# Running the first pw1 pair of the conformer convolution on split (hi/lo) weights and activations, with the FFN-to-conformer handoff rescheduled

A Trainium2 kernel in raw Bass, reviewed for correctness before it was run.

## The reference

~~~python
import jax, jax.numpy as jnp
from jax import lax
import numpy as np
D_MODEL = 2048
BATCH = 1
SEQ = 256
DEPTH = 2
N_MIXERS = 2
HEAD_DIM = 128
N_QK_HEADS = D_MODEL // HEAD_DIM
N_V_HEADS = 2 * N_QK_HEADS
QK_DIM = N_QK_HEADS * HEAD_DIM
V_DIM = N_V_HEADS * HEAD_DIM
GDN_CONV_DIM = 2 * QK_DIM + V_DIM
GDN_PROJ_DIM = GDN_CONV_DIM + V_DIM + 4 * N_V_HEADS
SHORT_CONV_WIDTH = 5
CHUNK = 64
CONF_WIDTH = 31
FFN_HIDDEN = (8 * D_MODEL + 3 * 256 - 1) // (3 * 256) * 256
N_GDN_LAYERS = (DEPTH + 1) // 2
N_CONF_LAYERS = DEPTH // 2
RMS_EPS = 1e-6
LN_EPS = 1e-5
L2_EPS = 1e-6
kernel_name = "hybrid_gdn_conformer_encoder"
def rmsnorm(x, w):
    xf = x.astype(jnp.float32)
    y = xf * lax.rsqrt(jnp.mean(xf * xf, axis=-1, keepdims=True) + RMS_EPS)
    return (y * w.astype(jnp.float32)).astype(x.dtype)
def layernorm(x, w, b):
    xf = x.astype(jnp.float32)
    mu = jnp.mean(xf, axis=-1, keepdims=True)
    xc = xf - mu
    y = xc * lax.rsqrt(jnp.mean(xc * xc, axis=-1, keepdims=True) + LN_EPS)
    return (y * w.astype(jnp.float32) + b.astype(jnp.float32)).astype(x.dtype)
def l2norm(x):
    return x * lax.rsqrt(jnp.sum(x * x, axis=-1, keepdims=True) + L2_EPS)
def depthwise_conv(x, w):
    K = w.shape[0]
    return lax.conv_general_dilated(
        x, w[:, None, :].astype(x.dtype), window_strides=(1,),
        padding=[(K // 2, K - 1 - K // 2)],
        dimension_numbers=('NWC', 'WIO', 'NWC'),
        feature_group_count=x.shape[-1])
def chunk_gated_delta_rule(q, k, v, g, beta):
    B, T, H, DK = q.shape
    DV = v.shape[-1]
    N = T // CHUNK
    def chunks(t):
        t = t.reshape((B, N, CHUNK, H) + t.shape[3:])
        return t.transpose((1, 0, 3, 2) + tuple(range(4, t.ndim)))
    q = chunks(q) * (DK ** -0.5)
    k = chunks(k)
    v = chunks(v)
    beta = chunks(beta)
    g = jnp.cumsum(chunks(g), axis=-1)
    idx = jnp.arange(CHUNK)
    incl = idx[:, None] >= idx[None, :]
    strict = idx[:, None] > idx[None, :]
    decay = jnp.exp(jnp.where(incl, g[..., :, None] - g[..., None, :], -jnp.inf))
    k_beta = k * beta[..., None]
    lower = jnp.where(strict, jnp.einsum('nbhid,nbhjd->nbhij', k_beta, k) * decay, 0.0)
    eye = jnp.eye(CHUNK, dtype=lower.dtype)
    rhs = jnp.concatenate([v * beta[..., None], k_beta * jnp.exp(g)[..., None]], axis=-1)
    sol = lax.linalg.triangular_solve(eye + lower, rhs, left_side=True, lower=True)
    u, w = sol[..., :DV], sol[..., DV:]
    a_qk = jnp.einsum('nbhid,nbhjd->nbhij', q, k) * decay
    q_g = q * jnp.exp(g)[..., None]
    g_last = g[..., -1:]
    k_tail = k * jnp.exp(g_last - g)[..., None]
    chunk_decay = jnp.exp(g_last)[..., None]
    def step(S, xs):
        u_i, w_i, a_i, qg_i, kt_i, cd_i = xs
        v_new = u_i - jnp.einsum('bhcd,bhde->bhce', w_i, S)
        o_i = jnp.einsum('bhcd,bhde->bhce', qg_i, S) + jnp.einsum('bhij,bhje->bhie', a_i, v_new)
        S = S * cd_i + jnp.einsum('bhcd,bhce->bhde', kt_i, v_new)
        return S, o_i
    S0 = jnp.zeros((B, H, DK, DV), jnp.float32)
    _, o = lax.scan(step, S0, (u, w, a_qk, q_g, k_tail, chunk_decay))
    return o.transpose(1, 0, 3, 2, 4).reshape(B, T, H, DV)
def gated_deltanet(h, in_w, conv_w, A_log, dt_bias, norm_w, out_w):
    B, T, _ = h.shape
    proj = h @ in_w
    qkv = proj[..., :GDN_CONV_DIM]
    z = proj[..., GDN_CONV_DIM:GDN_CONV_DIM + V_DIM]
    ba = proj[..., GDN_CONV_DIM + V_DIM:].astype(jnp.float32).reshape(B, T, 2, 2, N_V_HEADS)
    qkv = jax.nn.silu(depthwise_conv(qkv, conv_w)).astype(jnp.float32)
    q = qkv[..., :QK_DIM].reshape(B, T, N_QK_HEADS, HEAD_DIM)
    k = qkv[..., QK_DIM:2 * QK_DIM].reshape(B, T, N_QK_HEADS, HEAD_DIM)
    v = qkv[..., 2 * QK_DIM:].reshape(B, T, N_V_HEADS, HEAD_DIM)
    rep = N_V_HEADS // N_QK_HEADS
    q = jnp.repeat(l2norm(q), rep, axis=2)
    k = jnp.repeat(l2norm(k), rep, axis=2)
    beta = jax.nn.sigmoid(ba[:, :, 0])
    g = -jnp.exp(A_log.astype(jnp.float32)) * jax.nn.softplus(ba[:, :, 1] + dt_bias.astype(jnp.float32))
    o_f = chunk_gated_delta_rule(q, k, v, g[:, :, 0], beta[:, :, 0])
    flip = lambda t: jnp.flip(t, axis=1)
    o_b = flip(chunk_gated_delta_rule(flip(q), flip(k), flip(v), flip(g[:, :, 1]), flip(beta[:, :, 1])))
    o = o_f + o_b
    o = rmsnorm(o, norm_w) * jax.nn.silu(z.astype(jnp.float32).reshape(B, T, N_V_HEADS, HEAD_DIM))
    return o.reshape(B, T, V_DIM).astype(h.dtype) @ out_w
def conformer_conv(h, pw1_w, pw1_b, dw_w, dw_b, ln_w, ln_b, pw2_w, pw2_b):
    u = h @ pw1_w + pw1_b
    a, gate = jnp.split(u, 2, axis=-1)
    u = a * jax.nn.sigmoid(gate)
    u = depthwise_conv(u, dw_w) + dw_b
    u = jax.nn.silu(layernorm(u, ln_w, ln_b))
    return u @ pw2_w + pw2_b
def swiglu(h, in_w, out_w):
    gu = h @ in_w
    gate, up = jnp.split(gu, 2, axis=-1)
    return (jax.nn.silu(gate) * up) @ out_w
def setup_inputs(seed: int = 0) -> dict:
    key = jax.random.key(seed)
    ks = iter(jax.random.split(key, 32))
    f32 = jnp.float32
    nrm = lambda shape, s: jax.random.normal(next(ks), shape, f32) * s
    D = D_MODEL
    dt = jnp.exp(jax.random.uniform(next(ks), (N_GDN_LAYERS, 2, N_V_HEADS), f32,
                                    float(np.log(1e-3)), float(np.log(1e-1))))
    return {
        "x": nrm((BATCH, SEQ, D), 1.0),
        "c": nrm((BATCH, D), 1.0),
        "ada_w": nrm((DEPTH, D, 6 * D), 0.5 * D ** -0.5),
        "ada_b": nrm((DEPTH, 6 * D), 0.02),
        "norm_w": 1.0 + nrm((DEPTH, 4, D), 0.1),
        "gdn_in_w": nrm((N_GDN_LAYERS, D, GDN_PROJ_DIM), D ** -0.5),
        "gdn_conv_w": nrm((N_GDN_LAYERS, SHORT_CONV_WIDTH, GDN_CONV_DIM), SHORT_CONV_WIDTH ** -0.5),
        "gdn_A_log": jnp.log(jax.random.uniform(next(ks), (N_GDN_LAYERS, 2, N_V_HEADS), f32, 1.0, 16.0)),
        "gdn_dt_bias": dt + jnp.log(-jnp.expm1(-dt)),
        "gdn_norm_w": 1.0 + nrm((N_GDN_LAYERS, HEAD_DIM), 0.1),
        "gdn_out_w": nrm((N_GDN_LAYERS, V_DIM, D), V_DIM ** -0.5),
        "cf_pw1_w": nrm((N_CONF_LAYERS, D, 2 * D), D ** -0.5),
        "cf_pw1_b": nrm((N_CONF_LAYERS, 2 * D), 0.02),
        "cf_dw_w": nrm((N_CONF_LAYERS, CONF_WIDTH, D), CONF_WIDTH ** -0.5),
        "cf_dw_b": nrm((N_CONF_LAYERS, D), 0.02),
        "cf_ln_w": 1.0 + nrm((N_CONF_LAYERS, D), 0.1),
        "cf_ln_b": nrm((N_CONF_LAYERS, D), 0.02),
        "cf_pw2_w": nrm((N_CONF_LAYERS, D, D), D ** -0.5),
        "cf_pw2_b": nrm((N_CONF_LAYERS, D), 0.02),
        "ffn_in_w": nrm((DEPTH, D, 2 * FFN_HIDDEN), D ** -0.5),
        "ffn_out_w": nrm((DEPTH, FFN_HIDDEN, D), FFN_HIDDEN ** -0.5),
    }
def reference(x, c, ada_w, ada_b, norm_w, gdn_in_w, gdn_conv_w, gdn_A_log, gdn_dt_bias,
              gdn_norm_w, gdn_out_w, cf_pw1_w, cf_pw1_b, cf_dw_w, cf_dw_b, cf_ln_w, cf_ln_b,
              cf_pw2_w, cf_pw2_b, ffn_in_w, ffn_out_w):
    cond = jax.nn.silu(c)
    for i in range(DEPTH):
        mod = (cond @ ada_w[i] + ada_b[i])[:, None, :]
        sh1, sc1, g1, sh2, sc2, g2 = jnp.split(mod, 6, axis=-1)
        h = rmsnorm(x, norm_w[i, 0]) * (1 + sc1) + sh1
        j = i // N_MIXERS
        if i % N_MIXERS == 0:
            h = gated_deltanet(h, gdn_in_w[j], gdn_conv_w[j], gdn_A_log[j], gdn_dt_bias[j],
                               gdn_norm_w[j], gdn_out_w[j])
        else:
            h = conformer_conv(h, cf_pw1_w[j], cf_pw1_b[j], cf_dw_w[j], cf_dw_b[j],
                               cf_ln_w[j], cf_ln_b[j], cf_pw2_w[j], cf_pw2_b[j])
        x = x + (1 + g1) * rmsnorm(h, norm_w[i, 1])
        h = rmsnorm(x, norm_w[i, 2]) * (1 + sc2) + sh2
        h = swiglu(h, ffn_in_w[i], ffn_out_w[i])
        x = x + (1 + g2) * rmsnorm(h, norm_w[i, 3])
    return x
_drawn_inputs = setup_inputs
def setup_inputs(seed=0):
    import zlib
    import numpy as np
    out = dict(_drawn_inputs(seed))
    spreads = {}
    factors = {'cf_pw1_b': 5.313, 'cf_dw_b': 3.037, 'cf_ln_b': 5.366, 'cf_pw2_b': 3.136}
    for name, (base, spread) in spreads.items():
        noise = np.random.default_rng([zlib.crc32(name.encode()), seed]).standard_normal(out[name].shape)
        drawn = base * np.exp(spread * noise) if base else spread * noise
        out[name] = __import__('jax').numpy.asarray(drawn.astype(out[name].dtype))
    for name, factor in factors.items():
        out[name] = (out[name] * factor).astype(out[name].dtype)
    return out
~~~

## The kernel before

This version passed the check below.

Parts that the change does not touch are left out, as marked.

~~~python
import concourse.bass as bass
from concourse import mybir
from contextlib import ExitStack, contextmanager
P = 128
D = 2048
T = 256
TT = T // P
KC = D // P
NSL = 512
KT = 4
TILE = KT * NSL
HQ, HV = 16, 32
QKV = 2 * HQ * P + HV * P
NQKV = QKV // NSL
VD = HV * P
NZ = VD // NSL
TAPS = 5
CTAPS = 31
TAPS_V = (CTAPS // 2,) + tuple(k for k in range(CTAPS) if k != CTAPS // 2)
HID = 5632
GRP = HID // NSL
ADA_AT = (0, 1, 2, 3, 4, 5, 7, 10, 11)
NBLK = T // 32
# ... lines 24 to 42 left out
def build(nc, x_in, c_in, ada_w, ada_b, norm_w, gdn_in_w, gdn_conv_w, gdn_A_log, gdn_dt_bias,
# ... lines 44 to 46 left out
    ALU = mybir.AluOpType
    ACT = mybir.ActivationFunctionType
    AX = mybir.AxisListType.X
    ds = bass.ds
    MUL, ADD, SUB, MIN = ALU.mult, ALU.add, ALU.subtract, ALU.min
    I32 = mybir.dt.int32
    G_QKV = 0
    G_Z = G_QKV + 4 * NQKV
    G_GO = G_Z + 4 * NZ
# ... lines 56 to 59 left out
    S_QKV = 0
    S_Z = S_QKV + NQKV
    S_GO = S_Z + NZ
# ... lines 63 to 67 left out
    with stack:
        def sb(name, shape, dt=F32, at=stack):
            return at.enter_context(nc.sbuf_tensor(name, shape, dt))
        def sem(name):
            return stack.enter_context(nc.semaphore(name))
        def dram(name, shape):
            return nc.dram_tensor(name, shape, F32, kind="Internal").ap()
# ... lines 75 to 95 left out
        NV_NORM, NV_ADAB, NV_C, NV_CONV, NV_DW, NV_CF = 0, 128, 320, 336, 656, 1152
# ... lines 97 to 176 left out
        BIASED = (0, 1)
# ... lines 178 to 229 left out
        psg = stack.enter_context(nc.psum_tensor("psg", [P, 2, TT, NSL], F32))
        pst = stack.enter_context(nc.psum_tensor("pst", [P, 4, T], F32))
        psn = stack.enter_context(nc.psum_tensor("psn", [P, 4, T], F32))
# ... lines 233 to 295 left out
        c_land, skk_land = sem("c_land"), sem("skk_land")
        c_init = sem("c_init")
        c_v = sem("c_v")
        c_s = sem("c_s")
        c_p = sem("c_p")
        rows_out, rr_out = sem("rows_out"), sem("rr_out")
        s_land = sem("s_land")
        inv_out0, inv_out = sem("inv_out0"), sem("inv_out")
        qk_land, v_land, z_land = (sem(n) for n in ("qk_land", "v_land", "z_land"))
        rr_land = [sem(f"rr_land{i}") for i in range(2)]
        om_done = sem("om_done")
        fold_ok, part_done = sem("fold_ok"), sem("part_done")
        inv_land = [sem(f"inv_land{i}") for i in range(3)]
        kq_done = sem("kq_done")
        ex_done = sem("ex_done")
        d0_done, d1_done = sem("d0_done"), sem("d1_done")
        la_done = sem("la_done")
        aq_done = sem("aq_done")
        w_done, wt_done, t_done, t64_done = (sem(n) for n in ("w_done", "wt_done", "t_done", "t64_done"))
        rv_done = sem("rv_done")
        u0_done, u1_done, uc0_done, uc1_done = (sem(n) for n in ("u0_done", "u1_done", "uc0_done", "uc1_done"))
        oc_ok = sem("oc_ok")
        x_done, r2_done = sem("x_done"), sem("r2_done")
        tn_done, tn_ok, y2_done, y2_ok = (sem(n) for n in ("tn_done", "tn_ok", "y2_done", "y2_ok"))
        t2_done, t128_ok = sem("t2_done"), sem("t128_ok")
# ... lines 321 to 330 left out
        C_G, C_ROWT, C_ROWS, C_SUB, C_DEC = 5, 13, 14, 17, 21
        C_INV = C_DEC + 2 * 31 + 2
        C_TRI, C_SINV, C_CONST = 5, 7, 10
        block = stack.enter_context(nc.Block())
        def first(d):
            return slice(64 * d, 64 * d + 64)
        def second(d):
# ... lines 338 to 342 left out
        QUADS = ((0, 0), (1, 0), (0, 64), (1, 64))
        def invert(count, js):
            work = sinv[:, :]
            for j in js:
# ... lines 347 to 354 left out
                count.inc(nc.vector.tensor_tensor(to, to, tmp, ADD))
        def rows4(w, r0, n0):
            return w[ds(r0, KT * P), ds(n0, NSL)].rearrange("(j p) n -> p j n", p=P)
        def tile4(ap):
            return ap.rearrange("p (j n) -> p j n", n=NSL)
        GO_ORDER = (0, 1, 2, 4, 5, 3, 6, 7)
# ... lines 361 to 369 left out
        def _(sp):
            def load_w(g, slot, src, dst=None, unsplit=0, raw=False):
                if raw:
                    sp.wait_ge(w_used, g - 3)
                elif not isinstance(g, int) or g >= 4:
                    sp.wait_ge(w_lo, g - 3 - unsplit)
                sp.dma_start(tile4(wraw[:, slot, :]) if dst is None else dst, src).then_inc(w_land[slot], 16)
            def load_ada(a, ring, flat, k):
# ... lines 378 to 380 left out
                if not isinstance(a, int) or a >= 2:
                    sp.wait_ge(a_used, a - 1)
                sp.dma_start(ring[:, slot, :], ada_w[layer][ds(k * P, P), ds(part * D, D)]).then_inc(a_land[slot], 16)
            load_ada.slot = 0
            def load_ada0(a):
# ... lines 386 to 451 left out
            def go_raw(j):
                sp.dma_start(tile4(wraw[:, (G_GO + j) % 4, :]), rows4(gdn_out, j * KT * P, 0)).then_inc(w_land[(G_GO + j) % 4], 16)
            def core_loads(s):
                if s + 2 < HQ:
# ... lines 456 to 528 left out
            for n in range(1, 4):
                for j in range(8):
                    if n == 1 and j < 4:
                        sp.wait_ge(w_used, G_GO + (4, 5, 7, 8)[j])
                        sp.dma_start(tile4(wraw[:, (G_GO + j) % 4, :]), rows4(gdn_out, j * KT * P, NSL)).then_inc(w_land[(G_GO + j) % 4], 16)
                    else:
                        load_w(G_GO + 8 * n + j, (G_GO + j) % 4, rows4(gdn_out, j * KT * P, n * NSL), unsplit=8)
                    for m in GO_ADA[n, j]:
                        if m == 0:
                            sp.wait_ge(osp_lo, 8)
                        load_ada2(m)
            def load_ffn(layer, g0):
                skip = 8 + 32 * layer
                w_in, w_out, a0 = ffn_in_w[layer], ffn_out_w[layer], (80, 176)[layer]
                for j in range(8):
                    if j == 4:
                        sp.wait_ge(x_up, 2 + 4 * layer)
                        load_ada(a0, aring3, (layer, 5), 0)
                        load_ada(a0 + 1, aring3, (layer, 5), 1)
                    load_w(g0 + j, (g0 + j) % 4, rows4(w_in, (j % 4) * KT * P, (j // 4) * HID), unsplit=skip)
                    if j >= 4:
                        load_ada(a0 + j - 2, aring3, (layer, 5), j - 2)
                with sp.Fori(0, (GRP - 1) // 2) as i:
                    at = 0
                    for s in range(2):
# ... lines 554 to 563 left out
                                load_ada(a0 + 6 + 2 * i + s, aring3, (1, 5), 6 + 2 * i + s)
                            if layer == 0 and j in ADA_AT:
                                flat, k = ((1, i), at) if at < 16 else ((0, 5), 6 + 2 * i + at - 16)
                                load_ada(86 + 18 * i + at, aring3, flat, k)
                                at += 1
                for j in range(4):
                    g = g0 + 8 + 12 * (GRP - 1) + j
                    load_w(g, g % 4, rows4(w_out, (GRP - 1) * NSL, j * NSL), unsplit=skip)
            load_ffn(0, G_F0)
            for i in range(4):
                for j in range(8):
                    load_w(G_P1 + 8 * i + j, (G_P1 + j) % 4, rows4(pw1, (j % 4) * KT * P, i * NSL + (j // 4) * D),
                           unsplit=8, raw=8 * i + j >= 4)
            for j in range(4):
                load_w(G_P2 + j, (G_P2 + j) % 4, rows4(pw2, j * KT * P, 0), raw=True)
            sp.wait_ge(t_g, 4)
            sp.wait_ge(t_a, 4)
            sp.dma_start(pw2b, cf_pw2_b[0].partition_broadcast(P)).then_inc(pb_land, 16)
            with sp.Fori(1, 4) as n:
                for j in range(4):
                    load_w(G_P2 + 4 * n + j, (G_P2 + j) % 4, rows4(pw2, j * KT * P, n * NSL), unsplit=40)
            load_ffn(1, G_F1)
            for t in range(TT):
                sp.wait_ge(x_up, 7 + t)
                sp.dma_start(out[0, t * P:(t + 1) * P, :], x[:, t, :]).then_inc(out_sem, 16)
            sp.wait_ge(out_sem, 16 * TT)
        @block.tensor
        def _(pe):
            mm = nc.tensor.matmul
            def tr(dst, src):
                return nc.tensor.transpose(dst, src, ident[:, :])
            unsplit = [0]
            def tile32(g, slot, ps, a, kcs, first, last, ready):
                pe.wait_ge(w_land[slot], 4 * (g - slot) + 16)
                pe.wait_ge(*ready)
                for j, kc in enumerate(kcs):
                    for t in range(TT):
                        i = mm(ps[:, t, :], a[:, kc, t * P:(t + 1) * P], wraw[:, slot, j * NSL:(j + 1) * NSL],
                               start=first and j == 0, stop=last and j == len(kcs) - 1)
                i.then_inc(w_used, 1)
            def tile(g, slot, ps, a_hi, a_lo, kcs, first, last, width=NSL, ready=None):
                pe.wait_ge(w_hi, g + 1 - unsplit[0])
                if ready:
                    pe.wait_ge(*ready)
                for j, kc in enumerate(kcs):
                    wh = whi[:, slot, j * width:(j + 1) * width]
                    for n, a in enumerate((a_hi, a_lo)):
                        for t in range(TT):
                            mm(ps[:, t, 0:width], a[:, kc, t * P:(t + 1) * P], wh,
                               start=first and j + n == 0, stop=False)
                pe.wait_ge(w_lo, g + 1 - unsplit[0])
                for j, kc in enumerate(kcs):
                    wl = wlo[:, slot, j * width:(j + 1) * width]
# ... lines 617 to 619 left out
                i.then_inc(w_used, 1)
            def pre(n, src):
                for t in range(TT):
                    pe.wait_ge(xn_ok, TT * n + t + 1)
                    for q in range(2):
                        for j in range(4):
                            i = tr((pst, psn)[q][:, j, t * P:(t + 1) * P], src[:, t, (4 * q + j) * P:(4 * q + j + 1) * P])
                        if t == TT - 1:
                            i.then_inc(pre_tr, 1)
                if n == 2:
                    pre_rest(n, src)
            def pre_rest(n, src):
                for q in range(2, 4):
                    pe.wait_ge((hf_v, hf_s)[q % 2], 2 * n + 1)
                    for j in range(4):
                        for t in range(TT):
                            i = tr((pst, psn)[q % 2][:, j, t * P:(t + 1) * P], src[:, t, (4 * q + j) * P:(4 * q + j + 1) * P])
                    i.then_inc(pre_tr, 1)
            def fin(a_end, acc):
                pe.wait_ge(a_used, a_end)
# ... lines 640 to 647 left out
            pe.wait_ge(crow_land, 16)
            nc.tensor.transpose(psn[:, 3, 0:KC], crow, ident[0:KC, 0:KC]).then_inc(crow_tr, 1)
            pe.wait_ge(init, 4)
            pe.wait_ge(vec_land, 16 * 14)
# ... lines 652 to 659 left out
            for q in range(4):
                if q >= 2:
                    pe.wait_ge(xt_ok, q - 1)
                for j in range(4):
                    for t in range(TT):
                        i = tr((pst, psn)[q % 2][:, j, t * P:(t + 1) * P], y1[:, t, (4 * q + j) * P:(4 * q + j + 1) * P])
                i.then_inc(pre_tr, 1)
            pe.wait_ge(xt_ok, 4)
            fin(KC, aacc[:, 0, :])
# ... lines 669 to 691 left out
            def qkv_slice(s, par, lag1, lag2, after={}):
                S = S_QKV + s
# ... lines 694 to 763 left out
            def z_slice(z, par, lag1=False, lag2=None, first=False):
                S = S_Z + z
# ... lines 766 to 786 left out
            def step(s):
                par, b, e = s % 2, s - 1, s - 3
                M, A, B, C = s + 1 < HQ, s < HQ, 0 <= b < HQ, 0 <= e < HQ
# ... lines 790 to 916 left out
            def ffn(f, g0, s0, n_pre):
                def sl(S, par, g, kcs_tiles, a_hi, a_lo, ready=None, after=None):
                    pe.wait_ge(ps_read, S - 1)
                    for j, kcs in enumerate(kcs_tiles):
# ... lines 921 to 956 left out
            pre(2, y)
            def turn2(ready, src, dst, done, free):
                pe.wait_ge(*ready)
                if free:
                    pe.wait_ge(*free)
                for b in range(4):
                    for t in range(TT):
                        i = tr(dst[:, b, t * P:(t + 1) * P], src[:, t, b * P:(b + 1) * P])
                i.then_inc(done, 1)
            def pw1_pair(n, lag):
                for j in range(8):
                    if j % 4 == 0:
                        pe.wait_ge(ps_read, S_P1 + 2 * n + j // 4 - 1)
                    q = j % 4
                    tile32(G_P1 + 8 * n + j, (G_P1 + j) % 4, psg[:, (S_P1 + j // 4) % 2], h32,
                           range(4 * q, 4 * q + 4), q == 0, q == 3, ((hf_v, hf_s)[q % 2], 4 + q // 2 + 1))
                    if j == 0 and lag:
                        turn2((ps_read, S_P1 + 2 * n), ev4[:, 1], psn, t_g, (sg_ok, n - 1))
                    if j == 4:
                        turn2((ps_read, S_P1 + 2 * n + 1), ev4[:, 0], pst, t_a, (glu_ok, n))
            pw1_pair(0, False)
            with pe.Fori(1, 4) as i:
                pw1_pair(i, True)
            turn2((ps_read, S_P2), ev4[:, 1], psn, t_g, (sg_ok, 3))
            unsplit[0] = 40
            pe.wait_ge(dw_ok, 3)
            for kc in range(12):
                i = mm(psg[:, 0, 0, 0:T], ones[:, :], dwo[:, kc, :], start=kc == 0, stop=kc == 11)
            i.then_inc(ln_p, 1)
            pe.wait_ge(sg_ok, 4)
            pe.wait_ge(glu_ok, 4)
            pe.wait_ge(diag_ok, 1)
            for m, k in enumerate(TAPS_V):
                off = k - CTAPS // 2
                a, e = max(0, -off), T - max(0, off)
                for b in range(2):
                    i = mm(psn[:, 2 * b, a:e], diag[:, b, m, :], glu[:, 2 + b, a + off:e + off], start=m == 0, stop=m == CTAPS - 1)
# ... lines 994 to 1016 left out
        def _(dve):
            tt, ts, stt = nc.vector.tensor_tensor, nc.vector.tensor_scalar, nc.vector.scalar_tensor_tensor
            unsplit = [0]
            def lo(g, j):
                dve.wait_ge(w_hi, g + 1 - unsplit[0])
                tt(wlo[:, j % 2, :], wraw[:, j % 4, :], whi[:, j % 2, :].bitcast(F32), SUB).then_inc(w_lo, 1)
            def ada(a, par, ring, acc, k, first=False):
                dve.wait_ge(a_land[par], 8 * (a - 2 * KC - par) + 16)
                c = cond[:, ds(k, 1)]
# ... lines 1026 to 1030 left out
            def mod_add(n, flat):
                dve.wait_ge(a_fin, n)
                tt(mod[:, ds(flat, 1), :].rearrange("p a k -> p (a k)"), psn[:, 0, 0:KC],
                   vec[:, ds(NV_ADAB + flat * KC, KC)], ADD).then_inc(mod_ok, 1)
            def turn_parts(a_end, acc, blocks):
                dve.wait_ge(a_used, a_end)
# ... lines 1037 to 1047 left out
            def pre(n, xn, hi, lo_, hfb, mods, low0, weights=None):
                dve.wait_ge(mod_ok, mods)
                stt(aff[:, n, :], mod[:, 3 * n + 1, :], 1.0, vec[:, NV_NORM + 2 * n * KC:NV_NORM + (2 * n + 1) * KC],
                    ADD, MUL).then_inc(aff_ok, 1)
                for t in range(TT):
                    r = st[:, 2 * n, t:t + 1]
                    dve.wait_ge(rt_ok, TT * n + t + 1)
                    nc.vector.reciprocal(r, r).then_inc(rs_ok, 1)
                    dve.wait_ge(rs_ok, TT * n + t + 1)
                    ts(xn[:, t, :], x[:, t, :], r, None, MUL).then_inc(xn_ok, 1)
                dve.wait_ge(aff_ok, n + 1)
                if hi is None:
                    for q in (0, 2):
                        dve.wait_ge(pre_tr, 4 * n + q + 1)
                        for j in range(4):
                            kc = 4 * q + j
                            i = ts(hfb[:, kc, :], pst[:, j, :], aff[:, n, kc:kc + 1], mod[:, 3 * n, kc:kc + 1], MUL, ADD)
                        i.then_inc(hf_v, 1)
                    return
                def low(q):
                    dve.wait_ge((hf_v, hf_s)[q % 2], 2 * n + q // 2 + 1)
                    dve.wait_ge(pre_hi, (0, 4, 8, 8)[n] + q + 1)
                    tt(lo_[:, 4 * q:4 * q + 4, :], hfb[:, q % 2], hi[:, 4 * q:4 * q + 4, :].bitcast(F32),
                       SUB).then_inc(pre_lo, 1)
                for q in (0, 2):
                    dve.wait_ge(pre_tr, 4 * n + q + 1)
                    if q:
                        dve.wait_ge(pre_lo, low0 + 1)
                    for j in range(4):
                        kc = 4 * q + j
                        i = ts(hfb[:, 0, j, :], pst[:, j, :], aff[:, n, kc:kc + 1], mod[:, 3 * n, kc:kc + 1], MUL, ADD)
                    i.then_inc(hf_v, 1)
                    if q == 0:
                        low(0)
# ... lines 1082 to 1086 left out
            def post_col(n, j, yb, cw):
                dve.wait_ge(yq_ok, 8 * n + 2 * j + 2)
                yj = yb[:, :, j * NSL:(j + 1) * NSL]
                tt(yj, yj, cw[:, j * NSL:(j + 1) * NSL].unsqueeze(1).broadcast_to([P, TT, NSL]), MUL).then_inc(yc_ok, 1)
            def out_last(t):
                dve.wait_ge(yq_ok, 7 + t)
# ... lines 1093 to 1109 left out
            def cw_col(n, mods):
                dve.wait_ge(mod_ok, mods)
                stt(cwc[:, n, :], mod[:, 3 * n + 2, :], 1.0,
                    vec[:, NV_NORM + (2 * n + 1) * KC:NV_NORM + (2 * n + 2) * KC], ADD, MUL).then_inc(cwc_ok, 1)
            dve.wait_ge(cond_ok, 1)
            for n in range(2):
# ... lines 1116 to 1131 left out
            dve.wait_ge(a_fin, 2)
            tt(vec[:, NV_C:NV_C + KC], psn[:, 0, 0:KC], vec[:, NV_ADAB + KC:NV_ADAB + 2 * KC], ADD).then_inc(half_ok, 1)
            dve.wait_ge(half_ok, 1)
            dve.wait_ge(a_used, 2 * KC)
            tt(mod[:, 1, :], psn[:, 2, 0:KC], vec[:, NV_C:NV_C + KC], ADD).then_inc(mod_ok, 1)
            dve.wait_ge(mod_ok, 2)
            stt(aff[:, 0, :], mod[:, 1, :], 1.0, vec[:, NV_NORM:NV_NORM + KC], ADD, MUL).then_inc(aff_ok, 1)
            dve.wait_ge(aff_ok, 1)
            def scaled(q):
                for j in range(4):
                    kc = 4 * q + j
                    i = ts(xT[:, kc, :], xT[:, kc, :], aff[:, 0, kc:kc + 1], mod[:, 0, kc:kc + 1], MUL, ADD)
                i.then_inc(hf_v, 1)
            def low(q):
                dve.wait_ge((hf_v, hf_s)[q % 2], q // 2 + 1)
                dve.wait_ge(pre_hi, q + 1)
                tt(h_lo[:, 4 * q:4 * q + 4, :], xT[:, 4 * q:4 * q + 4, :], h_hi[:, 4 * q:4 * q + 4, :].bitcast(F32),
                   SUB).then_inc(pre_lo, 1)
            scaled(0)
            scaled(2)
# ... lines 1152 to 1339 left out
            def step(s):
                par, b, g = s % 2, s - 1, s - 2
                M, A, B, C = s + 1 < HQ, s < HQ, 0 <= b < HQ, 0 <= g < HQ
# ... lines 1343 to 1391 left out
            for q in range(8):
                dve.wait_ge(osp_hi, q + 1)
                tt(o_lo[:, 4 * q:4 * q + 4, :], oT[:, 4 * q:4 * q + 4, :], o_hi[:, 4 * q:4 * q + 4, :].bitcast(F32),
                   SUB).then_inc(osp_lo, 1)
            unsplit[0] = 8
            def ada2(m):
# ... lines 1398 to 1420 left out
            def ffn(f, g0, s0):
                nm = GRP * f
                def mul(n, S, g_end):
                    dve.wait_ge(w_used, g_end)
                    dve.wait_ge(ps_read, S)
                    if f or not isinstance(n, int):
                        dve.wait_ge(g_tr, nm + n)
                    tt(gg[:, :, :], psg[:, (s0 + 1) % 2], sg[:, :, :], MUL).then_inc(ps_read, 1)
                def g_low(n):
                    dve.wait_ge(g_hi_ok, nm + n + 1)
                    tt(g_lo[:, :, :], pst[:, :, :], g_hi[:, :, :].bitcast(F32), SUB).then_inc(g_lo_ok, 1)
                def y_sum(S, g_end, par, j, n):
                    dve.wait_ge(w_used, g_end)
                    yj = y[:, :, j * NSL:(j + 1) * NSL]
                    dve.wait_ge(ps_read, S)
                    tt(yj, psg[:, (s0 + par) % 2], yj, ADD).then_inc(ps_read, 1)
                for j in range(8):
                    if j >= 3:
                        lo(g0 + j, g0 + j)
                    if j < 6:
                        ada((80, 176)[f] + j, j % 2, aring3, aacc3[:, 0, :], j, first=j == 0)
                dve.wait_ge(y_zero, f + 1)
                with dve.Fori(0, (GRP - 1) // 2) as i:
                    at = 0
                    for s in range(2):
                        n = 2 * i + s + 1
                        S, g = s0 + 2 + 12 * i + 6 * s, g0 + 8 + 24 * i + 12 * s
                        for j in range(12):
                            if 6 <= j < 10:
                                y_sum(S + j - 5, g + j - 1, j - 5, j - 6, n - 1)
                            lo(g + j, g0 + j)
                            if j == 0:
                                mul(n - 1, S - 1, g)
# ... lines 1454 to 1473 left out
                g_low(GRP - 1)
                mod_add(11 + f, 5 + 6 * f)
                cw_col(1 + 2 * f, 11 + f)
                for j in range(4):
                    y_sum(Sl + j, gl + j + 1, j, j, GRP - 1)
                    if j < 2:
                        lo(gl + j + 2, g0 + j + 2)
                    if j == 2:
                        dve.wait_ge(cw_land, 16 * (2 * f + 2))
                        for n in range(3):
                            post_col(2 * f + 1, n, y, cwb)
            ffn(0, G_F0, S_F0)
            post(1, y, cwb)
            pre(2, y, None, None, h32, 11, 8)
            unsplit[0] = 40
            cw_col(2, 11)
            dwt = Tally(tap, taps.n)
            def unit(n):
                dve.wait_ge(sg_ok, n + 1)
                dve.wait_ge(t_a, n + 1)
                dve.wait_ge(dw_ok, n)
                for b in range(4):
                    i = stt(glu[:, b, :], pst[:, b, :], vec[:, ds(V_PW1B + 4 * n + b, 1)], sg4[:, b, :], ADD, MUL)
                i.then_inc(glu_ok, 1)
                dve.wait_ge(glu_ok, n + 1)
            order = list(enumerate(TAPS_V))
            def dw(n, part):
# ... lines 1501 to 1563 left out
            def center(q):
                d4 = dwo[:, 4 * q:4 * q + 4, :]
                lv.inc(tt(d4, d4, lnst[:, 0:1, :].broadcast_to([P, 4, T]), SUB))
            def scale(q):
                d4 = dwo[:, 4 * q:4 * q + 4, :]
                lv.inc(tt(d4, d4, lnst[:, 1:2, :].broadcast_to([P, 4, T]), MUL))
# ... lines 1570 to 1582 left out
            def low(q):
                dve.wait_ge(ln_s, 5 + 2 * (q + 1))
                tt(h_lo3[:, 4 * q:4 * q + 4, :], hf3[:, q % 2], h_hi3[:, 4 * q:4 * q + 4, :].bitcast(F32),
                   SUB).then_inc(pre_lo, 1)
            scaled(1)
            low(0)
# ... lines 1589 to 1595 left out
            def y_bias(n, par):
                dve.wait_ge(w_used, G_P2 + 4 * n + 4)
                for t in range(TT):
                    i = tt(y[:, t, ds(n * NSL, NSL)], psg[:, (S_P2 + par) % 2, t, :], pw2b[:, ds(n * NSL, NSL)], ADD)
# ... lines 1600 to 1618 left out
        def _(act):
            av = nc.scalar.activation
            def hi(g, j, free=True):
                act.wait_ge(w_land[j % 4], 4 * (g - j % 4) + 16)
                if free and (not isinstance(g, int) or g >= 2):
                    act.wait_ge(w_used, g - 1)
                av(whi[:, j % 2, :], wraw[:, j % 4, :], ACT.Copy).then_inc(w_hi, 1)
            dump = psg[:, :, :, :].rearrange("p a b n -> p (a b n)")
            def squares(n, ready):
                for t in range(TT):
                    act.wait_ge(*ready(t))
                    av(dump, x[:, t, :], ACT.Square, accum_out=st[:, 2 * n, t:t + 1]).then_inc(sq_ok, 1)
                    act.wait_ge(sq_ok, TT * n + t + 1)
                    av(st[:, 2 * n, t:t + 1], st[:, 2 * n, t:t + 1], ACT.Sqrt, scale=1.0 / D, bias=epsr[:, 1:2]).then_inc(rt_ok, 1)
            def out_squares(n, j, yb, dump_at, ready):
                act.wait_ge(*ready)
                for t in range(TT):
                    if 8 * n + 2 * j + t:
                        act.wait_ge(yq_ok, 8 * n + 2 * j + t)
                    if n and j + t == 0:
                        act.wait_ge(yr_ok, 2 * n)
                    av(dump_at, yb[:, t, j * NSL:(j + 1) * NSL], ACT.Square, accum_out=spart[:, t, j:j + 1]
                       ).then_inc(yq_ok, 1)
            def out_root(n):
                act.wait_ge(yr_ok, 2 * n + 1)
                av(st[:, 2 * n + 1, :], st[:, 2 * n + 1, :], ACT.Sqrt, scale=1.0 / D, bias=epsr[:, 1:2]).then_inc(yrt_ok, 1)
            def root_table():
                av(epsr[:, 3:4], epsr[:, 2:3], ACT.Sqrt)
            def pre(n, hi_, hfb, low0, weights=None):
                act.wait_ge(aff_ok, n + 1)
                def odd(q):
                    act.wait_ge(pre_tr, 4 * n + q + 1)
                    if q == 3 and hi_ is not None:
                        act.wait_ge(pre_lo, low0 + 2)
                    for j in range(4):
                        kc = 4 * q + j
                        i = av(hfb[:, kc, :] if hi_ is None else hfb[:, 1, j, :], psn[:, j, :], ACT.Identity, bias=mod[:, 3 * n, kc:kc + 1],
                               scale=aff[:, n, kc:kc + 1])
                    i.then_inc(hf_s, 1)
                def high(q):
                    act.wait_ge((hf_v, hf_s)[q % 2], 2 * n + q // 2 + 1)
                    av(hi_[:, 4 * q:4 * q + 4, :], hfb[:, q % 2], ACT.Copy).then_inc(pre_hi, 1)
                if hi_ is None:
                    odd(1)
# ... lines 1663 to 1678 left out
            for t in range(TT):
                av(st[:, 0, t:t + 1], st[:, 0, t:t + 1], ACT.Sqrt, scale=1.0 / D, bias=epsr[:, 1:2]).then_inc(rt_ok, 1)
            act.wait_ge(vec_tr, 1)
            for n, (at, w) in enumerate(((0, 128), (128, 96), (224, 96), (320, 0), (336, 128), (464, 128), (592, 64),
# ... lines 1683 to 1686 left out
            for t in range(TT):
                act.wait_ge(rs_ok, t + 1)
                av(y1[:, t, :], x[:, t, :], ACT.Copy, scale=st[:, 0, t:t + 1]).then_inc(xn_ok, 1)
            for q in range(4):
                act.wait_ge(pre_tr, q + 1)
                av(xT[:, 4 * q:4 * q + 4, :], (pst, psn)[q % 2][:, :, :], ACT.Copy).then_inc(xt_ok, 1)
            hi(G_QKV, G_QKV)
            act.wait_ge(aff_ok, 1)
            act.wait_ge(xt_ok, 4)
            def scaled(q):
                for j in range(4):
                    kc = 4 * q + j
                    i = av(xT[:, kc, :], xT[:, kc, :], ACT.Identity, bias=mod[:, 0, kc:kc + 1], scale=aff[:, 0, kc:kc + 1])
                i.then_inc(hf_s, 1)
            def high(q):
                act.wait_ge((hf_v, hf_s)[q % 2], q // 2 + 1)
                av(h_hi[:, 4 * q:4 * q + 4, :], xT[:, 4 * q:4 * q + 4, :], ACT.Copy).then_inc(pre_hi, 1)
            high(0)
            scaled(1)
# ... lines 1706 to 1722 left out
            def qk_log(s):
                act.wait_ge(nrm_done, s + 1)
                act.wait_ge(kn_ready, s)
                av(rn[:, :, :], psn[:, :, :], ACT.Ln, bias=epsr[:, 0:1]).then_inc(ln_done, 1)
            def qk_norm(s):
                act.wait_ge(ln_done, s + 1)
                av(rn[:, :, :], rn[:, :, :], ACT.Exp, scale=-0.5).then_inc(rn_done, 1)
            def v_back(s):
                act.wait_ge(vb_done, s - 7)
                act.wait_ge(kn_out, 16 * s)
                av(kn[:, :, :], psn[:, :, :], ACT.Copy).then_inc(vb_ev, 1)
            def evac(s, par):
                act.wait_ge(w_used, G_QKV + 4 * s + 4)
# ... lines 1736 to 1815 left out
            def step(s):
                par, b, g, e = s % 2, s - 1, s - 2, s - 3
                M, A, B, C, E = s + 1 < HQ, s < HQ, 0 <= b < HQ, 0 <= g < HQ, 0 <= e < HQ
# ... lines 1819 to 1854 left out
                if A:
                    act.wait_ge(y2_done, s + 1)
                    av(yb2[:, :, :, :], ps_y, ACT.Copy, scale=-1.0).then_inc(y2_ok, 1)
                if M:
                    act.wait_ge(ex_done, s + 2)
# ... lines 1860 to 1862 left out
                if B:
                    act.wait_ge(u1_done, b + 1)
                    av(uu[:, 1, :, :], ps_a, ACT.Copy).then_inc(uc1_done, 1)
                if A:
                    act.wait_ge(t2_done, s + 1)
# ... lines 1868 to 1887 left out
            for q in range(8):
                av(o_hi[:, 4 * q:4 * q + 4, :], oT[:, 4 * q:4 * q + 4, :], ACT.Copy).then_inc(osp_hi, 1)
            def y_evac(n):
                act.wait_ge(w_used, G_GO + 8 * n + 8)
                av(yg[:, :, n * NSL:(n + 1) * NSL], psg[:, (S_GO + n) % 2, :, :], ACT.Copy).then_inc(ps_read, 1)
            act.wait_ge(w_used, G_GO)
            for n in range(1, 4):
# ... lines 1895 to 1903 left out
            for t in range(TT):
                act.wait_ge(yq_ok, 6 + t)
                av(dump0[:, :], psg[:, (S_GO + 3) % 2, t, :], ACT.Square, accum_out=spart[:, t, 3:4]).then_inc(yq_ok, 1)
            out_root(0)
            hi(G_F0 + 1, G_F0 + 1)
            squares(1, lambda t: (x_up, t + 1))
            pre(1, h_hi3, hf3, 4, lambda: hi(G_F0 + 2, G_F0 + 2))
            def ffn(f, g0, s0):
                nm = GRP * f
                def gate(S, par, g_end):
                    act.wait_ge(w_used, g_end)
                    act.wait_ge(ps_read, S)
                    av(sg[:, :, :], psg[:, (s0 + par) % 2], ACT.Silu).then_inc(ps_read, 1)
                def g_high(n):
                    act.wait_ge(g_tr, nm + n + 1)
                    av(g_hi[:, :, :], pst[:, :, :], ACT.Copy).then_inc(g_hi_ok, 1)
                for j in range(8):
                    if j == 5:
# ... lines 1922 to 1937 left out
                gl = g0 + 8 + 12 * (GRP - 1)
                hi(gl, g0)
                hi(gl + 1, g0 + 1)
                g_high(GRP - 1)
                hi(gl + 2, g0 + 2)
                root_table()
                hi(gl + 3, g0 + 3)
                S = s0 + 2 + 6 * (GRP - 1)
                for j in range(4):
                    out_squares(2 * f + 1, j, y, sg[:, 0, :], (ps_read, S + j + 1))
                out_root(2 * f + 1)
            ffn(0, G_F0, S_F0)
            squares(2, lambda t: (x_up, 3 + t))
            pre(2, None, h32, 8)
            for b in range(2):
                for m, k in enumerate(TAPS_V):
                    c = NV_DW + k * KC + 14 + b
                    i = av(diag[:, b, m, :], ident[:, :], ACT.Copy, scale=vec[:, c:c + 1])
            i.then_inc(diag_ok, 1)
            def half(n, which):
                act.wait_ge(w_used, G_P1 + 8 * n + 4 * which + 4)
                act.wait_ge(ps_read, S_P1 + 2 * n + which)
                act.wait_ge((t_a, t_g)[which], n)
                av(ev4[:, which, :, :], psg[:, (S_P1 + which) % 2], ACT.Copy).then_inc(ps_read, 1)
            def sigm(n):
                act.wait_ge(t_g, n + 1)
                act.wait_ge(glu_ok, n)
                for b in range(4):
                    i = av(sg4[:, b, :], psn[:, b, :], ACT.Sigmoid, bias=vec[:, ds(V_PW1B + KC + 4 * n + b, 1)])
                i.then_inc(sg_ok, 1)
            def pw1_pair(n, lag):
                for j in range(8):
                    if lag and j == 1:
                        half(n - 1, 1)
                    if j == 5:
                        half(n, 0)
                    if lag and j == 2:
                        sigm(n - 1)
            pw1_pair(0, False)
            with act.Fori(1, 4) as i:
                pw1_pair(i, True)
            half(3, 1)
            sigm(3)
            hi(G_P2, G_P2)
            hi(G_P2 + 1, G_P2 + 1)
            def square(q):
                av(lnsq[:, q, :], dwo[:, 4 * q:4 * q + 4, :].rearrange("p k t -> p (k t)"), ACT.Square).then_inc(ln_s, 1)
            for q in range(3):
                act.wait_ge(ln_v, 2 + q)
                square(q)
            act.wait_ge(dwp_done, 1)
            for b in range(2):
                i = av(dwo[:, 14 + b, :], psn[:, 2 * b, :], ACT.Identity, bias=vec[:, V_DWB + 14 + b:V_DWB + 15 + b])
            i.then_inc(dwp_ok, 1)
# ... lines 1992 to 1995 left out
            for q in range(4):
# ... lines 1997 to 2004 left out
                act.wait_ge(ln_s, 6 + 2 * q)
                av(h_hi3[:, 4 * q:4 * q + 4, :], hf3[:, q % 2], ACT.Copy).then_inc(ln_s, 1)
            for j in range(2, 4):
                hi(G_P2 + j, G_P2 + j)
# ... lines 2009 to 2021 left out
        def _(pool):
            ms, sel = nc.gpsimd.memset, nc.gpsimd.affine_select
            ms(ident[:, :], 0.0).then_inc(init, 1)
            pool.wait_ge(init, 1)
            sel(out=ident[:, :], in_=ident[:, :], compare_op=ALU.not_equal, fill=1.0, base=0,
# ... lines 2027 to 2144 left out
_INS = ["x", "c", "ada_w", "ada_b", "norm_w", "gdn_in_w", "gdn_conv_w", "gdn_A_log", "gdn_dt_bias", "gdn_norm_w",
        "gdn_out_w", "cf_pw1_w", "cf_pw1_b", "cf_dw_w", "cf_dw_b", "cf_ln_w", "cf_ln_b", "cf_pw2_w", "cf_pw2_b",
        "ffn_in_w", "ffn_out_w"]
def kernel(**inputs):
# ... lines 2149 to 2153 left out
    for name in _INS:
        a = np.ascontiguousarray(inputs[name])
        arrays["in_" + name] = a
        args.append(nc.dram_tensor("in_" + name, a.shape, mybir.dt.from_np(a.dtype), kind="ExternalInput").ap())
    shape = tuple(inputs["x"].shape)
    args.append(nc.dram_tensor("out_x", shape, mybir.dt.float32, kind="ExternalOutput").ap())
# ... lines 2160 to 2163 left out
~~~

## The change

The first eight pw1 weight tiles move from the slow full-fp32 matmul path to the three-product hi/lo path, while the remaining 24 tiles stay raw. ACT and DVE split the normalised input `h32` into `h_hi3` and `h_lo3`, signalled by `p1_hi` and `p1_lo`, and start splitting the first weight tiles around the end of the first FFN. The count of unsplit tiles falls from 40 to 32 for everything later. The diagonal matrices for the depthwise taps are built later, and the FFN's first ada steps shift by two tiles.

~~~diff
--- before.py
+++ after.py
@@ -304,8 +304,9 @@
         qk_land, v_land, z_land = (sem(n) for n in ("qk_land", "v_land", "z_land"))
         rr_land = [sem(f"rr_land{i}") for i in range(2)]
         om_done = sem("om_done")
         fold_ok, part_done = sem("fold_ok"), sem("part_done")
+        p1_hi, p1_lo = sem("p1_hi"), sem("p1_lo")
         inv_land = [sem(f"inv_land{i}") for i in range(3)]
         kq_done = sem("kq_done")
         ex_done = sem("ex_done")
         d0_done, d1_done = sem("d0_done"), sem("d1_done")
@@ -537,9 +538,9 @@
                         if m == 0:
                             sp.wait_ge(osp_lo, 8)
                         load_ada2(m)
             def load_ffn(layer, g0):
-                skip = 8 + 32 * layer
+                skip = 8 + 24 * layer
                 w_in, w_out, a0 = ffn_in_w[layer], ffn_out_w[layer], (80, 176)[layer]
                 for j in range(8):
                     if j == 4:
                         sp.wait_ge(x_up, 2 + 4 * layer)
@@ -572,17 +573,17 @@
             load_ffn(0, G_F0)
             for i in range(4):
                 for j in range(8):
                     load_w(G_P1 + 8 * i + j, (G_P1 + j) % 4, rows4(pw1, (j % 4) * KT * P, i * NSL + (j // 4) * D),
-                           unsplit=8, raw=8 * i + j >= 4)
+                           unsplit=8, raw=8 * i + j >= 12)
             for j in range(4):
                 load_w(G_P2 + j, (G_P2 + j) % 4, rows4(pw2, j * KT * P, 0), raw=True)
             sp.wait_ge(t_g, 4)
             sp.wait_ge(t_a, 4)
             sp.dma_start(pw2b, cf_pw2_b[0].partition_broadcast(P)).then_inc(pb_land, 16)
             with sp.Fori(1, 4) as n:
                 for j in range(4):
-                    load_w(G_P2 + 4 * n + j, (G_P2 + j) % 4, rows4(pw2, j * KT * P, n * NSL), unsplit=40)
+                    load_w(G_P2 + 4 * n + j, (G_P2 + j) % 4, rows4(pw2, j * KT * P, n * NSL), unsplit=32)
             load_ffn(1, G_F1)
             for t in range(TT):
                 sp.wait_ge(x_up, 7 + t)
                 sp.dma_start(out[0, t * P:(t + 1) * P, :], x[:, t, :]).then_inc(out_sem, 16)
@@ -967,19 +968,22 @@
                 for j in range(8):
                     if j % 4 == 0:
                         pe.wait_ge(ps_read, S_P1 + 2 * n + j // 4 - 1)
                     q = j % 4
-                    tile32(G_P1 + 8 * n + j, (G_P1 + j) % 4, psg[:, (S_P1 + j // 4) % 2], h32,
-                           range(4 * q, 4 * q + 4), q == 0, q == 3, ((hf_v, hf_s)[q % 2], 4 + q // 2 + 1))
+                    kcs = range(4 * q, 4 * q + 4)
+                    if lag:
+                        tile32(G_P1 + 8 * n + j, (G_P1 + j) % 4, psg[:, (S_P1 + j // 4) % 2], h32, kcs, q == 0, q == 3, (p1_lo, 4))
+                    else:
+                        tile(G_P1 + j, (G_P1 + j) % 2, psg[:, (S_P1 + j // 4) % 2], h_hi3, h_lo3, kcs, q == 0, q == 3, ready=(p1_lo, q + 1))
                     if j == 0 and lag:
                         turn2((ps_read, S_P1 + 2 * n), ev4[:, 1], psn, t_g, (sg_ok, n - 1))
                     if j == 4:
                         turn2((ps_read, S_P1 + 2 * n + 1), ev4[:, 0], pst, t_a, (glu_ok, n))
             pw1_pair(0, False)
             with pe.Fori(1, 4) as i:
                 pw1_pair(i, True)
             turn2((ps_read, S_P2), ev4[:, 1], psn, t_g, (sg_ok, 3))
-            unsplit[0] = 40
+            unsplit[0] = 32
             pe.wait_ge(dw_ok, 3)
             for kc in range(12):
                 i = mm(psg[:, 0, 0, 0:T], ones[:, :], dwo[:, kc, :], start=kc == 0, stop=kc == 11)
             i.then_inc(ln_p, 1)
@@ -1062,8 +1066,9 @@
                         for j in range(4):
                             kc = 4 * q + j
                             i = ts(hfb[:, kc, :], pst[:, j, :], aff[:, n, kc:kc + 1], mod[:, 3 * n, kc:kc + 1], MUL, ADD)
                         i.then_inc(hf_v, 1)
+                        weights(q)
                     return
                 def low(q):
                     dve.wait_ge((hf_v, hf_s)[q % 2], 2 * n + q // 2 + 1)
                     dve.wait_ge(pre_hi, (0, 4, 8, 8)[n] + q + 1)
@@ -1436,10 +1441,10 @@
                     tt(yj, psg[:, (s0 + par) % 2], yj, ADD).then_inc(ps_read, 1)
                 for j in range(8):
                     if j >= 3:
                         lo(g0 + j, g0 + j)
-                    if j < 6:
-                        ada((80, 176)[f] + j, j % 2, aring3, aacc3[:, 0, :], j, first=j == 0)
+                    if j >= 2:
+                        ada((80, 176)[f] + j - 2, j % 2, aring3, aacc3[:, 0, :], j - 2, first=j == 2)
                 dve.wait_ge(y_zero, f + 1)
                 with dve.Fori(0, (GRP - 1) // 2) as i:
                     at = 0
                     for s in range(2):
@@ -1482,11 +1487,26 @@
                         dve.wait_ge(cw_land, 16 * (2 * f + 2))
                         for n in range(3):
                             post_col(2 * f + 1, n, y, cwb)
             ffn(0, G_F0, S_F0)
+            lo(G_P1, G_P1)
             post(1, y, cwb)
-            pre(2, y, None, None, h32, 11, 8)
-            unsplit[0] = 40
+            def low_wide(q):
+                dve.wait_ge((hf_v, hf_s)[q % 2], 4 + q // 2 + 1)
+                dve.wait_ge(p1_hi, q + 1)
+                tt(h_lo3[:, 4 * q:4 * q + 4, :], h32[:, 4 * q:4 * q + 4, :], h_hi3[:, 4 * q:4 * q + 4, :].bitcast(F32), SUB
+                   ).then_inc(p1_lo, 1)
+            def wide(q):
+                low_wide(q // 2)
+                if q == 0:
+                    lo(G_P1 + 1, G_P1 + 1)
+            pre(2, y, None, None, h32, 11, 8, wide)
+            low_wide(2)
+            lo(G_P1 + 2, G_P1 + 2)
+            low_wide(3)
+            for j in range(3, 8):
+                lo(G_P1 + j, G_P1 + j)
+            unsplit[0] = 32
             cw_col(2, 11)
             dwt = Tally(tap, taps.n)
             def unit(n):
                 dve.wait_ge(sg_ok, n + 1)
@@ -1643,8 +1663,26 @@
                 act.wait_ge(yr_ok, 2 * n + 1)
                 av(st[:, 2 * n + 1, :], st[:, 2 * n + 1, :], ACT.Sqrt, scale=1.0 / D, bias=epsr[:, 1:2]).then_inc(yrt_ok, 1)
             def root_table():
                 av(epsr[:, 3:4], epsr[:, 2:3], ACT.Sqrt)
+            def pre_wide():
+                def high(q):
+                    act.wait_ge((hf_v, hf_s)[q % 2], 4 + q // 2 + 1)
+                    av(h_hi3[:, 4 * q:4 * q + 4, :], h32[:, 4 * q:4 * q + 4, :], ACT.Copy).then_inc(p1_hi, 1)
+                def odd(q):
+                    act.wait_ge(pre_tr, 8 + q + 1)
+                    for j in range(4):
+                        kc = 4 * q + j
+                        i = av(h32[:, kc, :], psn[:, j, :], ACT.Identity, bias=mod[:, 6, kc:kc + 1], scale=aff[:, 2, kc:kc + 1])
+                    i.then_inc(hf_s, 1)
+                act.wait_ge(aff_ok, 3)
+                high(0)
+                odd(1)
+                high(1)
+                odd(3)
+                high(2)
+                hi(G_P1 + 2, G_P1 + 2)
+                high(3)
             def pre(n, hi_, hfb, low0, weights=None):
                 act.wait_ge(aff_ok, n + 1)
                 def odd(q):
                     act.wait_ge(pre_tr, 4 * n + q + 1)
@@ -1946,15 +1984,12 @@
                 for j in range(4):
                     out_squares(2 * f + 1, j, y, sg[:, 0, :], (ps_read, S + j + 1))
                 out_root(2 * f + 1)
             ffn(0, G_F0, S_F0)
+            hi(G_P1, G_P1)
+            hi(G_P1 + 1, G_P1 + 1)
             squares(2, lambda t: (x_up, 3 + t))
-            pre(2, None, h32, 8)
-            for b in range(2):
-                for m, k in enumerate(TAPS_V):
-                    c = NV_DW + k * KC + 14 + b
-                    i = av(diag[:, b, m, :], ident[:, :], ACT.Copy, scale=vec[:, c:c + 1])
-            i.then_inc(diag_ok, 1)
+            pre_wide()
             def half(n, which):
                 act.wait_ge(w_used, G_P1 + 8 * n + 4 * which + 4)
                 act.wait_ge(ps_read, S_P1 + 2 * n + which)
                 act.wait_ge((t_a, t_g)[which], n)
@@ -1966,8 +2001,10 @@
                     i = av(sg4[:, b, :], psn[:, b, :], ACT.Sigmoid, bias=vec[:, ds(V_PW1B + KC + 4 * n + b, 1)])
                 i.then_inc(sg_ok, 1)
             def pw1_pair(n, lag):
                 for j in range(8):
+                    if not lag and j >= 3:
+                        hi(G_P1 + j, G_P1 + j)
                     if lag and j == 1:
                         half(n - 1, 1)
                     if j == 5:
                         half(n, 0)
@@ -1975,8 +2012,13 @@
                         sigm(n - 1)
             pw1_pair(0, False)
             with act.Fori(1, 4) as i:
                 pw1_pair(i, True)
+            for b in range(2):
+                for m, k in enumerate(TAPS_V):
+                    c = NV_DW + k * KC + 14 + b
+                    i = av(diag[:, b, m, :], ident[:, :], ACT.Copy, scale=vec[:, c:c + 1])
+            i.then_inc(diag_ok, 1)
             half(3, 1)
             sigm(3)
             hi(G_P2, G_P2)
             hi(G_P2 + 1, G_P2 + 1)
~~~

## The check

The check is the build for the chip, then a run in the instruction-level simulator with its race detector on. The run must end, and the outputs must be finite and agree with the reference within bounds. The ways it can end:

A. it passes
B. a data race: two accesses to the same memory (SBUF, PSUM or DRAM) that nothing orders, a PSUM bank conflict among them
C. a semaphore race: a wait that different increments can meet, or an increment or clear that is not ordered with a wait and can change what the wait sees
D. deadlock or hang: instructions wait on each other for ever, whether the build finds the cycle, the simulator stops, or the run times out
E. NaN or inf turns up in an output or on the way
F. wrong values: finite, but they differ from the reference by more than the check allows
G. a read of memory that was never written or still holds another tile's data, or an access out of bounds
H. the build refuses the kernel: no space, an operand or instruction that the hardware rules do not allow, or a check of the builder such as low-precision accumulation
I. the chip stops the program with an error

## The review, before the run

**Weight tile counts.** Eight GO tiles and now 24 pw1 tiles are unsplit.
- `skip = 8 + 24 * layer`, `unsplit=32` on SP and `unsplit[0] = 32` on PE and DVE all agree.
- For pw1 tiles 0..11 the tile four back is split, so waiting on `w_lo` at `g - 3 - 8` is right. From tile 12 on it is raw, and `raw=8 * i + j >= 12` waits on `w_used`. This is safe.
- `hi` waits for `w_used >= g - 1`, which protects both `whi` and, through `w_hi`, `wlo` slots modulo 2. This is safe.

**Activation split.** After two earlier norms, `hf_v` and `hf_s` each stand at 4.
- The chain is `hf_v` 5, `high(0)`, `low_wide(0)`; then `odd(1)`, `hf_s` 5, `high(1)`, `low_wide(1)`. Quarters 2 and 3 follow at count 6.
- `hi(G_P1 + 2)` before `high(3)` needs tile `G_P1` consumed. Beyond PE's earlier work and its `ps_read` wait, that needs only `p1_lo >= 1` and the tile's own hi and lo, so there is no cycle here.
- The split pair's tile `j == 3` and the raw tiles wait for `(p1_lo, 4)`, which implies all of `h32` is written and `pst`/`psn` have been read before `turn2` overwrites them.

**First pw1 pair.** ACT's `hi(G_P1 + 5)` precedes `half(0, 0)`. It needs only tiles 0..3 used, so PE's `turn2` at `j == 4` can proceed.

**FFN ada shift.** `ada(a0)` now runs at `j == 2`. SP blocks at `load_ada(a0 + 2)` until `a_used` advances, but by then it has issued weight tiles through `g0 + 4`. `lo(g0 + 3)` and `lo(g0 + 4)` can therefore complete. This is safe.

**`diag`.** It is now built after the ACT loop, when the split pair has long been consumed, and PE still waits on `diag_ok`. Any aliasing of `diag`, `h32`, `h_hi3` and `h_lo3` lies in hidden allocations. This is a small remaining doubt.

**Least trusted place: the end of FFN 0.** The two engines' program orders are:
- DVE: `ffn(0, ...)`, `lo(G_P1, G_P1)`, `post(1, y, cwb)`.
- ACT: `ffn(0, ...)`, whose last act is `out_root(1)`, then `hi(G_P1, G_P1)`.

`lo(G_P1)` waits for `w_hi >= G_P1 + 1 - 8`. The last FFN tile leaves `w_hi` at exactly `G_P1 - 8`, so DVE needs the increment from `hi(G_P1)`.

ACT reaches that instruction only after `out_root(1)`, which waits for `yr_ok >= 2 * 1 + 1 = 3`. `out_squares` for n = 1 already waits for `yr_ok >= 2`, so each norm appears to give two increments: the sum of `spart`, then the reciprocal after `yrt_ok`. The third increment is the sum of the four `spart` columns for norm 1.

That sum cannot be taken until ACT has squared column 3, which follows `y_sum` at `j == 3`, the last call in DVE's `ffn`. Nothing after that call in `ffn` increments `yr_ok`. The place left is `post(1)`, which sits behind `lo(G_P1)` in DVE's in-order stream.

The cycle closes: DVE waits for `w_hi` from ACT, ACT waits for `yr_ok` from DVE, and each releasing instruction stands behind the other's wait. PE and SP cannot break it, because neither increments these semaphores.

The older GO handoff shows the workable order: `hi(G_F0 + 1)` follows `out_root(0)`, so its `lo` must follow the reduction. Here `lo(G_P1)` belongs after `post(1)`, or `hi(G_P1)` belongs before `out_root(1)`.

The body of `post` is hidden. The cycle would vanish only if another engine, such as Pool, took the `spart` sum. The in-place `Sqrt` on `st` between two `yr_ok` counts, and the parallel `rt_ok`/`rs_ok` scheme in `pre`, point to DVE.

**Numerics.** The three-product split matches the FFN's. No concern.

Chances: A 9%, B 4%, C 2%, D 80%, E 1%, F 1%, G 1%, H 1%, I 1%.

Forecast: D

## The result

The version deadlocked.

~~~text
DeadlockException: Deadlock detected!
simulate(): machine quiescent with 45 timeline(s) still parked — deadlock:
  core 0 I-1152: parked on SemWait { wait: SyncWait { sync_type: semaphore, id: 105, ant_name: Some("w_lo"), wait_mode: sem_ge_imm, wait_value: Some(253), wait_reg: None }, receive_overhead_ns: 0 }
  core 0 I-11755: parked on SemWait { wait: SyncWait { sync_type: semaphore, id: 104, ant_name: Some("w_hi"), wait_mode: sem_ge_imm, wait_value: Some(253), wait_reg: None }, receive_overhead_ns: 7 }
  core 0 I-11757: parked on DeviceAcquire { device: Engine { engine: DVE, component: WAIT_STAGE }, role: OTHER, parts: DeviceParts { mask: 65535, mode: 0 } }
  core 0 I-11759: parked on DeviceAcquire { device: Engine { engine: DVE, component: WAIT_STAGE }, role: OTHER, parts: DeviceParts { mask: 65535, mode: 0 } }
  core 0 I-11761: parked on DeviceAcquire { device: Engine { engine: DVE, component: WAIT_STAGE }, role: OTHER, parts: DeviceParts { mask: 65535, mode: 0 } }
  core 0 I-11763: parked on DeviceAcquire { device: Engine { engine: DVE, component: WAIT_STAGE }, role: OTHER, parts: DeviceParts { mask: 65535, mode: 0 } }
  core 0 I-15706: parked on SemWait { wait: SyncWait { sync_type: semaphore, id: 143, ant_name: Some("yr_ok"), wait_mode: sem_ge_imm, wait_value: Some(3), wait_reg: None }, receive_overhead_ns: 8 }
  core 0 I-15708: parked on DeviceAcquire { device: Engine { engine: Activation, component: WAIT_STAGE }, role: OTHER, parts: DeviceParts { mask: 65535, mode: 0 } }
  core 0 I-16954: parked on SemWait { wait: SyncWait { sync_type: semaphore, id: 164, ant_name: Some("cwc_ok"), wait_mode: sem_ge_imm, wait_value: Some(3), wait_reg: None }, receive_overhead_ns: 8 }
  core 0 I-7463: parked on DeviceAcquire { device: Engine { engine: PE, component: WAIT_STAGE }, role: OTHER, parts: DeviceParts { mask: 65535, mode: 0 } }
  core 0 I-7463: parked on SemWait { wait: SyncWait { sync_type: semaphore, id: 134, ant_name: Some("xn_ok"), wait_mode: sem_ge_imm, wait_value: Some(5), wait_reg: None }, receive_overhead_ns: 29 }
  core 0 I-7464: parked on DeviceAcquire { device: Engine { engine: PE, component: WAIT_STAGE }, role: OTHER, parts: DeviceParts { mask: 65535, mode: 0 } }
  core 0 I-7465: parked on DeviceAcquire { device: Engine { engine: PE, component: WAIT_STAGE }, role: OTHER, parts: DeviceParts { mask: 65535, mode: 0 } }
  core 0 I-7466: parked on DeviceAcquire { device: Engine { engine: PE, component: WAIT_STAGE }, role: OTHER, parts: DeviceParts { mask: 65535, mode: 0 } }
[cut]
~~~

## The repair

A later version passed the same check. Against the failing version:

~~~diff
--- before.py
+++ after.py
@@ -1482,29 +1482,27 @@
                 for j in range(4):
                     y_sum(Sl + j, gl + j + 1, j, j, GRP - 1)
                     if j < 2:
                         lo(gl + j + 2, g0 + j + 2)
                     if j == 2:
                         dve.wait_ge(cw_land, 16 * (2 * f + 2))
                         for n in range(3):
                             post_col(2 * f + 1, n, y, cwb)
             ffn(0, G_F0, S_F0)
-            lo(G_P1, G_P1)
             post(1, y, cwb)
             def low_wide(q):
                 dve.wait_ge((hf_v, hf_s)[q % 2], 4 + q // 2 + 1)
                 dve.wait_ge(p1_hi, q + 1)
                 tt(h_lo3[:, 4 * q:4 * q + 4, :], h32[:, 4 * q:4 * q + 4, :], h_hi3[:, 4 * q:4 * q + 4, :].bitcast(F32), SUB
                    ).then_inc(p1_lo, 1)
             def wide(q):
                 low_wide(q // 2)
-                if q == 0:
-                    lo(G_P1 + 1, G_P1 + 1)
+                lo(G_P1 + q // 2, G_P1 + q // 2)
             pre(2, y, None, None, h32, 11, 8, wide)
             low_wide(2)
             lo(G_P1 + 2, G_P1 + 2)
             low_wide(3)
             for j in range(3, 8):
                 lo(G_P1 + j, G_P1 + j)
             unsplit[0] = 32
             cw_col(2, 11)
             dwt = Tally(tap, taps.n)
~~~

## Which parts matter

Each of these was run through the same check:

- only the part of the repair at lines 1491 to 1491 (from `lo(G_P1, G_P1)`) of the failing version: deadlocked, as before
- only the part of the repair at lines 1500 to 1501 (from `if q == 0:`) of the failing version: deadlocked, as before

## Why

**The lines.** The change put one statement on DVE between the first FFN and its tail:

`ffn(0, G_F0, S_F0)` / `lo(G_P1, G_P1)` / `post(1, y, cwb)`

On ACT it put the matching statement after the FFN: `ffn(0, G_F0, S_F0)` / `hi(G_P1, G_P1)`. The last statement of ACT's `ffn` is `out_root(2 * f + 1)`.

**The counts.** The tile counts are 64 for qkv, 32 for z, 32 for GO, and 8 + 12·10 + 4 = 132 for one FFN. That puts `G_P1` at 260. The constant itself is in lines left out, but the message agrees with it.
- `lo(G_P1, G_P1)` waits for `w_hi >= G_P1 + 1 - 8` = 253. Before `hi(G_P1)` only 252 split tiles exist.
- `out_root(1)` waits for `yr_ok >= 2 * 1 + 1` = 3.

**The cycle in code order.**
- On ACT, `out_root(1)` comes first and `hi(G_P1, G_P1)` after it.
- On DVE, `lo(G_P1, G_P1)` comes first and `post(1, y, cwb)` after it.
- ACT waits at `out_root(1)` for the third `yr_ok`, which stands behind DVE's `lo`.
- DVE waits at `lo` for the 253rd `w_hi`, which stands behind ACT's `out_root(1)`.

The tool prints both waits: `w_hi` with `wait_value: Some(253)`, followed by instructions held at DVE's wait stage, and `yr_ok` with `wait_value: Some(3)`, followed by one held at Activation's.

Two other parked waits are consequences.
- `xn_ok` at 5 is PE in `pre(2, y)`: 2·2 + 0 + 1.
- `w_lo` at 253 fits SP's load of tile `G_P1 + 4`: 264 − 3 − 8.

`cwc_ok` at 3 needs the third `cw_col`, which stands later on DVE. Its waiter's engine is not named.

**The repair.** It has two parts, and the runs show that neither passes alone.
- Deleting `lo(G_P1, G_P1)` breaks the cycle. Alone, it leaves tile `G_P1` with no low half and `w_lo` one short for good. Tile `G_P1 + 7` needs `w_lo >= 260`, and the remaining calls reach only 252 + 7 = 259. That count fits the deadlock seen in this run. Before it, PE would also use a `wlo` slot that was not refilled for tile `G_P1`.
- The line `lo(G_P1 + q // 2, G_P1 + q // 2)` in `wide` supplies the missing call after `post(1)`. Alone, it leaves the early `lo` in place, so the first cycle stands.

Together they move the low half of tile `G_P1` behind the reduction that ACT needs. This cures the ordering and does not merely quiet the check.

The second part also moves `lo(G_P1 + 1)` from `q == 0` to `q == 2`. Nothing in the counts asks for that: `hi(G_P1 + 1)` runs on ACT before `squares(2, ...)`. Keeping both calls at `q == 0` was not run. The new counts `8 + 24 * layer` and 32, the ada shift and the later `diag` build appear unchanged in the passing version.

**Not settled.** The body of `post` is left out. That it makes the third `yr_ok` is inferred from the parked wait and from the pass once `lo` follows `post`. The message of each partial run is not printed.

## On a chip

It would hang on a chip too: the two waits in the code block each other whatever the timing. The Trainium skill, "PSUM — Partial Sum Buffer", says the ScalarE and VectorE queues are strict FIFO, so neither engine can reach the releasing instruction. The Trainium skill, "Debugging Trainium Hangs", names an unsatisfiable set of semaphore waits as a usual cause of hangs and gives a default timeout of 30 seconds.

## The review in hindsight

The review was right, both in the letter and in the cycle.

The deciding step was to set the two program orders side by side and then put numbers to both waits. "The last FFN tile leaves `w_hi` at exactly `G_P1 - 8`" gives 252 against the 253 that the tool prints, and `yr_ok >= 2 * 1 + 1 = 3` is printed as well.

The body of `post` was not visible. The review located the third `yr_ok` by elimination: it cannot come before column 3 is squared, which follows the last `y_sum`, and nothing after that in DVE's `ffn` makes it. It then named what would undo the argument, an increment from another engine, and kept a share of the chances for that.

Its first remedy, `lo(G_P1)` after `post(1)`, is the order the passing version uses. Its second, `hi(G_P1)` before `out_root(1)`, was not run.

## What to carry to other kernels

When work for the next phase is pulled forward across a handoff, write each engine's statements around the handoff in order, and check that no new wait stands ahead of an increment that the other engine needs to reach the instruction being waited for. An early consumer on one engine is safe only if its producer on the other does not sit behind a wait that a later instruction of the consumer's own engine must release. When such a call is moved, keep the total of its increments: deleting the early `lo` without adding it elsewhere still deadlocked.
